# A change to a kernel

A Trainium2 kernel in raw Bass. Each change is traced through the code before it is run; then its result is given, and at the end why.

## The inputs

From the reference program:

~~~python
D_MODEL = 1024
BATCH = 1
SEQ = 256
DEPTH = 2
EPS = 1e-6
ROPE_THETA = 10000.0
D_FF = 2816
GDN_HEADS = 4
GDN_DK = 128
GDN_DV = 128
GDN_CONV = 4
GDN_CHUNK = 64
RET_HEADS = 4
RET_DK = 64
RET_DV = 128
RET_CHUNK = 64
DIL_HEADS = 4
DIL_DH = 128
DIL_PATTERNS = ((128, 1), (512, 4), (2048, 16))
DIFF_HEADS = 4
DIFF_DK = 64
DIFF_DV = 128
Q_BLOCK = 128
GDN_QK_W = GDN_HEADS * GDN_DK
GDN_V_W = GDN_HEADS * GDN_DV
GDN_CONV_W = 2 * GDN_QK_W + GDN_V_W
RET_QK_W = RET_HEADS * RET_DK
RET_V_W = RET_HEADS * RET_DV
IN0_SPLITS = (GDN_CONV_W, GDN_V_W, GDN_HEADS, GDN_HEADS, RET_QK_W, RET_QK_W, RET_V_W, RET_V_W)
IN0_W = sum(IN0_SPLITS)
MIX0_W = GDN_V_W + RET_V_W
DIL_W = DIL_HEADS * DIL_DH
DIFF_QK_W = DIFF_HEADS * 2 * DIFF_DK
DIFF_V_W = DIFF_HEADS * DIFF_DV
IN1_SPLITS = (DIL_W, DIL_W, DIL_W, DIFF_QK_W, DIFF_QK_W, DIFF_V_W)
IN1_W = sum(IN1_SPLITS)
MIX1_W = DIL_W + DIFF_V_W
MEM_LEN = 256
GROUP_WIDTH = D_MODEL // 2
D_MIX = 3 * GROUP_WIDTH
MOBA_HEAD_DIM = 64
def setup_inputs(seed=0):
    out = dict(first_inputs(seed))
    for name, value in second_inputs(seed + 1).items():
        if name != "x":
            out[name + "_2"] = value
    return out
def setup_inputs(seed=0):
    import zlib
    import numpy as np
    out = dict(_drawn_inputs(seed))
    spreads = {}
    factors = {'l0_ffn1_norm': 3.757,
     'l0_gdn_norm': 5.034,
     'l0_ffn2_norm': 6.21,
     'l1_ffn1_norm': 6.699,
     'l1_mix_norm': 3.939,
     'l1_lambda_q1': 5.287,
     'l1_lambda_k1': 7.792,
     'l1_lambda_q2': 4.146,
     'l1_lambda_k2': 7.163,
     'l1_diff_norm': 6.354,
     'l1_ffn2_norm': 8.0,
     'norm_g_2': 4.076,
     'moba_q_norm_2': 8.0,
     'moba_k_norm_2': 8.0,
     'hgrn_lb_logits_2': 3.26,
     'hgrn_o_norm_2': 6.318,
     'mem_norm_g_2': 8.0,
     'mem_q_norm_2': 8.0,
     'mem_k_norm_2': 8.0}
    for name, (base, spread) in spreads.items():
        noise = np.random.default_rng([zlib.crc32(name.encode()), seed]).standard_normal(out[name].shape)
        drawn = base * np.exp(spread * noise) if base else spread * noise
        out[name] = jnp.asarray(drawn.astype(out[name].dtype))
    for name, factor in factors.items():
        out[name] = (out[name] * factor).astype(out[name].dtype)
    return out
~~~

## The kernel

This version passes the check below. Parts that the changes do not touch are left out, as marked.

~~~python
import math
from contextlib import ExitStack
import numpy as np
import concourse.bass as bass
from concourse import mybir
F32 = mybir.dt.float32
F32R = mybir.dt.float32r
I32 = mybir.dt.int32
U32 = mybir.dt.uint32
ALU = mybir.AluOpType
ACT = mybir.ActivationFunctionType
AX = mybir.AxisListType.X
P = 128
SEQ = 256
TILES = SEQ // P
D = 1024
DC = D // P
# ... lines 18 to 22 left out
SLOTS = 3
# ... lines 24 to 38 left out
GAINS = ["ffn0", "mix0", "ffn1", "ffn2", "mix1", "ffn3", "mem0", "final", "pre0", "mem1", "pre1"]
# ... lines 40 to 46 left out
SMALL_W = _at
def tables():
# ... lines 49 to 53 left out
    def swap(n, half, signs=True, width=None):
# ... lines 55 to 60 left out
    def rope(dim):
# ... lines 62 to 64 left out
        return np.tile(np.cos(ang), (reps, 1)).astype(f), np.tile(np.sin(ang), (reps, 1)).astype(f)
# ... lines 66 to 85 left out
    half = 8
# ... lines 87 to 102 left out
    arrays, places = [], []
# ... lines 104 to 108 left out
        arrays.append(np.ascontiguousarray(np.concatenate([np.asarray(a, f) for _, a in s], axis=1)))
# ... lines 110 to 118 left out
PAIRS = DC // 2
# ... lines 120 to 138 left out
def halves(panels):
    out, late = [], []
    panels = panels[:-2] + [p[:2] for p in panels[-2:]]
# ... lines 142 to 162 left out
def late_splits_of(before):
    out = [("dve", "split_lo", (LATE[before][0] - 1,))]
    for n in range(*LATE[before]):
        out += [("act", "split_hi", (n,)), ("dve", "split_lo", (n,))]
    return out
def square_sums(tag):
    return [("pool", "add", (tag, b)) for b in range(1, PAIRS)]
def columns(tag, b):
    return [(e, k, (tag, c)) for c in (2 * b, 2 * b + 1) for e, k in (("act", "x_hi"), ("dve", "x_lo"))]
def norm_steps(tag):
# ... lines 173 to 180 stand in the diff
def panel_steps(name, extra=None, start=0, stop=None):
    return sum(panel_list(name, extra, start, stop), [])
def panel_list(name, extra=None, start=0, stop=None):
    all_ = []
    for k in range(start, N_OF[name] if stop is None else stop):
        out = []
        all_.append(out)
        n = BASE[name] + k
        out.append(("pe", "panel", (name, k)))
        if not name.startswith("out"):
            out.append(("dve" if (name, k) in EVACUATED_BY_DVE else "act", "evacuate", (name, k)))
        late = LATE.get(name, (0, 0))
        if n + SLOTS < PANELS and not late[0] <= n + SLOTS < late[1]:
            out += splits(n + SLOTS)[:1 if n + SLOTS == late[0] - 1 else 2]
        out += (extra or {}).get(k, [])
    return all_
def ffn_tail(f):
# ... lines 198 to 205 stand in the diff
    out += merge([[("pe", "cumsum", ())], [("dve", "gc", ())] + both(("dve", "gap"), ("act", "decay")), both(("dve", "decay_mask"))],
                 rounds(NORM_COLS, [("dq", 0), ("dq", 1), ("dk", 0), ("dk", 1)]))
# ... lines 208 to 259 left out
def late_splits(name):
    n = BASE[name] + N_OF[name]
    return splits(n + 1, n + 2)
def y_splits(l, b):
    return [("act", "y_hi", (l, b)), ("dve", "y_lo", (l, b))]
def splits(*ns):
    return [(e, k, (n,)) for n in ns for e, k in (("act", "split_hi"), ("dve", "split_lo"))]
def row_stats(tag, t):
    return [("act", "sumsq", (tag, t, 0)), ("act", "sumsq", (tag, t, 1)), ("act", "row_rstd", (tag, t))]
def mem_norm(l):
    tag = f"mem{l}"
    return [("pool", "load", (tag,))] + row_stats(tag, 0) + row_stats(tag, 1) + \
        [("dve", "scale", (tag, t)) for t in (0, 1)] + [("pe", "turn_x", (tag, b)) for b in range(PAIRS)]
def all_columns(tag):
    return sum((columns(tag, b) for b in range(PAIRS)), [])
def scaled(tag):
# ... lines 276 to 286 stand in the diff
    for p, (product, evacuate, *late) in enumerate(panel_list("in0", None, 0, 6)):
        out.append(product)
        if p == 0:
            out += [("pe", "norm_sum", ("mix0",)), ("act", "rstd", ("mix0",)), ("pe", "ab_mm", ())]
# ... lines 291 to 297 left out
    out += ffn_steps(1) + ffn_tail(1) + ffn_steps(2) + ffn_tail(2) + norm_steps("mix1") + [("dve", "lam_mul", ())]
    first, second, *others = panel_list("in1", None, 0, 4)
    out += first[:1] + [("pe", "half", ("in1", 1, 0)), ("pe", "norm_sum", ("mix1",)), ("act", "rstd", ("mix1",)), ("pe", "half", ("in1", 1, 1))]
# ... lines 301 to 303 left out
    turns = [s for s in stats if s[1] == "turn_x"]
# ... lines 305 to 343 left out
        for half in range(2):
# ... lines 345 to 354 left out
def at(engine, kind, *args):
    return COUNT_AT[engine, kind, args]
def build(nc, x_in, mem_in, pos_in, panels, gains, small_in, tab0, tab1, tab2, tab3, out):
    with ExitStack() as ctx:
# ... lines 359 to 373 left out
        gain_c = sb("gain_c", [P, DC, len(GAINS)])
        r_b = sb("r_b", [P, SEQ])
        const = sb("const", [P, tab0.shape[1]])
        table = sb("table", [P, TABLE_W])
        small = sb("small", [P, SMALL_W])
# ... lines 379 to 382 left out
        ps = ctx.enter_context(nc.psum_tensor("ps", [P, 8, 512], F32))
        gate_x, silu_buf, g32, up_x = xn[:, 1536:2048], pair[:, 512:1024], pair[:, 1024:1536], pair[:, 1536:2048]
        sq = [pair[:, 0:512], pair[:, 512:1024]]
# ... lines 386 to 396 left out
        def region(a, *shape):
            n = int(np.prod(shape))
            v = work[:, a:a + n]
            if len(shape) == 2:
                return v.rearrange("p (a b) -> p a b", a=shape[0])
            if len(shape) == 3:
                return v.rearrange("p (a b c) -> p a b c", a=shape[0], b=shape[1])
            return v
        def grid(ap, a):
            return ap.rearrange("p (a b) -> p a b", a=a)
# ... lines 407 to 410 left out
        ident = cst("ident")
# ... lines 412 to 461 left out
        half_mean, rstd, sumsq = stat[:, 0:2], stat[:, 2:4], stat[:, 98:102]
# ... lines 463 to 472 left out
        done = {e: sem(f"{e}_done") for e in ("pe", "act", "dve", "pool")}
        pe_done, act_done, dve_done, pool_done = (done[e] for e in ("pe", "act", "dve", "pool"))
        act_chain, dve_chain = sem("act_chain"), sem("dve_chain")
        panel_loaded = [sem(f"panel_loaded_{i}") for i in range(SLOTS)]
        panel_hi, panel_lo, panel_used = sem("panel_hi"), sem("panel_lo"), sem("panel_used")
# ... lines 478 to 480 left out
        first_hi, first_lo = sem("first_hi"), sem("first_lo")
        upper_hi = sem("upper_hi")
        upper_order = [a[0] for e, k, a in ORDER if (e, k) == ("act", "half_hi") and a[1] == 0]
        x_loaded = [sem(f"x_loaded_{b}") for b in range(PAIRS)]
        first_loaded = [[sem(f"first_loaded_{n}_{b}") for b in range(PAIRS - 1)] + [panel_loaded[n]] for n in (0, 1)]
        loads = ["gains", "const"] + [a[0] for e, k, a in ORDER if k == "load"]
        loaded = {n: sem(f"loaded_{n}") for n in loads}
# ... lines 488 to 563 left out
        for k in range(2):
# ... lines 565 to 570 left out
            for l in range(2):
# ... lines 572 to 576 left out
                dest[f"mem{l}", k] = (blocks(km, k), "cols", ACT.Copy)
                dest[f"mem{l}", 2 + k] = (rows(vm, k), "rows", ACT.Copy)
# ... lines 579 to 588 left out
        def sum_bank(tag):
            return 0 if tag.startswith("ffn") else 7
        def rb(n):
            return spread(r_b[:], n)
        def gain_col(tag, c):
            return gain_c[:, c, GAINS.index(tag):GAINS.index(tag) + 1]
        def slot_of(tag, c):
            return (FIRST_SLOT.get(tag, 0) + c) % 12
# ... lines 597 to 609 stand in the diff
            return x[:, c], ("dve", "residual", RESIDUALS[tag], c // 2)
        def back_bank(b):
# ... lines 612 to 623 stand in the diff
        last_use["mem0"] = ("dve", "cn_use", ("ro", 1))
        last_use["mem1"] = ("dve", "cn_use", ("ho0", 1))
        def of(j, const, step):
            return const if j is None else j * step + const
        def steps(engine, handlers):
            for e, kind, args in ORDER:
                if e == engine:
                    handlers[kind](*args)
        def delta_bank(t, i):
            return (0, 1, 2, 3, 6, 7)[3 * t + i]
        def out_block(l, b):
            first = (FIRST_SLOT[f"pre{l}"] + (b if b < 4 else b - 4)) % 12
            return slice(first, first + 2)
# ... lines 637 to 639 left out
        places = {"const": (const[:], tab0), "small": (small[:], small_in),
                  "tab1": (table[:, 0:tab1.shape[1]], tab1), "tab2": (table[:, 0:tab2.shape[1]], tab2),
                  "tab3": (table[:, 0:tab3.shape[1]], tab3),
                  "pos": (positions, pos_in.rearrange("(a n) -> a n", a=1).broadcast_to([P, SEQ])),
                  "mem0": (mem0_rows, mem_in), "mem1": (xn_rows, mem_in)}
        def load_quarter(engine, n, b):
            c = slice(QUARTER * b, QUARTER * b + QUARTER)
# ... lines 647 to 658 stand in the diff
                    return
                sp.wait_ge(panel_lo, g * SLOTS + (s + 1 - SLOTS))
                sp.dma_start(raw[:, s], panels[g * SLOTS + s]).then_inc(panel_loaded[s], 16)
            for s in range(2, SLOTS):
                load_panel(s, 0)
            with sp.Fori(1, PANELS // SLOTS) as g:
                for s in range(SLOTS):
                    load_panel(s, g)
            for s in range(PANELS % SLOTS):
                load_panel(s, PANELS // SLOTS)
        @block.gpsimd
        def _(pool):
            def load(tag):
                if tag == "tab1":
                    pool.wait_ge(panel_used, 2)
                if tag in last_use:
                    pool.wait_ge(done[last_use[tag][0]], at(*last_use[tag]))
                to, of_ = places[tag]
                pool.dma_start(to, of_).then_inc(loaded[tag], 16)
# ... lines 678 to 691 left out
            def add(tag, b):
                pool.wait_ge(act_done, at("act", "sq", tag, b))
# ... lines 694 to 704 left out
        def _(pe):
# ... lines 706 to 711 left out
            def product(slot, bank, form, half, c, first, shared, slots=range(DC)):
                o = ps[:, bank, SEQ * half:SEQ * (half + 1)]
                a = slots[c]
                if form == "cols":
                    l = weight(slot, c, P * half, P, UPW)
                    r = [act_hi[:, a, :], act_lo[:, a, :]]
                else:
                    l = [act_hi[:, a, P * half:P * half + P], act_lo[:, a, P * half:P * half + P]]
                    r = weight(slot, c, 0, UPW, UPW)
                return three(o, l, r, first, c == DC - 1, shared)
            def up(slot, bank, form, n, j=None, step=0, parts=(0, 1), slots=range(DC)):
                pe.wait_ge(panel_lo, of(j, n + 1, step))
                for half in parts:
                    for c in range(DC):
                        ins = product(slot, bank, form, half, c, c == 0, False, slots)
                if parts[-1] == 1:
                    ins.then_inc(panel_used, 1)
            def up_by_column(slot, bank, form, n, tag):
                pe.wait_ge(panel_lo, n + 1)
                if tag.startswith("mem"):
                    pe.wait_ge(dve_done, at("dve", "x_lo", tag, 7 if tag == "mem0" else 3))
                for c in range(DC):
                    pe.wait_ge(dve_done, at("dve", "x_lo", tag, c))
# ... lines 735 to 744 stand in the diff
                        pe.wait_ge(dve_done, at("dve", "x_lo", tag, c))
                    w = [weight(slot, c, P * half, P, UPW) for half in (0, 1)]
                    for half in (0, 1):
# ... lines 748 to 754 stand in the diff
                    for c in range(2):
                        o = ps[:, d // 2, SEQ * (d % 2):SEQ * (d % 2) + SEQ]
                        ins = three(o, weight(slot, c, P * d, P, D), [a[:, c, :] for a in parts],
                                    first and c == 0 and d % 2 == 0, last and c == 1, True)
                    if last and d % 2 and d < DC - 1:
                        ins.then_inc(bank_ready, 1)
                ins.then_inc(panel_used, 1)
            def down_rows(slot, parts, first, last, n):
                pe.wait_ge(panel_lo, n + 1)
                for t in range(TILES):
                    for half in range(2):
                        for c in range(2):
                            l = [a[:, c, P * t:P * t + P] for a in parts]
                            ins = three(ps[:, 2 * t + half], l, weight(slot, c, 512 * half, 512, D),
                                        first and c == 0, last and c == 1)
# ... lines 770 to 780 stand in the diff
                def gate_up(i, j=None):
                    n = b + 3 * i - 1
                    pe.wait_ge(gate_added, of(j, c + i, 2))
                    up_two(n % SLOTS, 4, n, j, 6, slots)
                    pe.wait_ge(up_added, of(j, c + i, 2))
                    up_two((n + 1) % SLOTS, 6, n + 1, j, 6, slots)
                def down_of(i, j=None):
                    n = b + (3 * i + 4 if i < UPS - 1 else 3 * UPS - 1)
# ... lines 789 to 794 stand in the diff
                        gate_up(i, j)
                        down_of(i - 1, j)
                gate_up(UPS - 1)
            def up_first(f):
                n = BASE[f"ffn{f}"] + 1
                up_two(n % SLOTS, 6, n, slots=[slot_of(f"ffn{f}", i) for i in range(DC)])
            def ffn_down(f, i):
                b, c = BASE[f"ffn{f}"], f * UPS
                n = b + (3 * i + 4 if i < UPS - 1 else 3 * UPS - 1)
                pe.wait_ge(gate_ready, c + i + 1)
                down(n % SLOTS, (g_hi[:, i % 2], g_lo[:, i % 2]), i == 0, i == UPS - 1, n)
            def panel(name, k, parts=(0, 1)):
                n = BASE[name] + k
                if name.startswith("out"):
# ... lines 809 to 821 left out
                    (down_rows if name == "out2_1" else down)(n % SLOTS, parts, k == 0, k == N_OF[name] - 1, n)
                else:
                    tag = {"in0": "mix0", "in1": "mix1", "in2_0": "pre0", "in2_1": "pre1"}.get(name, name)
                    if k >= 2:
                        e, *read = evac(name, k - 2)
                        pe.wait_ge(done[e], at(e, *read))
                    elif name.startswith("in2"):
                        pe.wait_ge(act_done, at("act", "evacuate", "mem" + name[-1], k + 2))
                    if k:
                        up(n % SLOTS, bank_of(name, k), dest[name, k][1], n, parts=parts, slots=[slot_of(tag, i) for i in range(DC)])
                    else:
# ... lines 833 to 840 stand in the diff
                        pe.wait_ge(gate_added, 4 * UPS)
                if tag == "mem1":
                    pe.wait_ge(dve_done, at("dve", "gate_out", ("matt0", 1)))
                for i in range(2):
                    for t in range(TILES):
                        a = SEQ * i + P * t
                        ins = pe.transpose(turned(tag, b)[:, a:a + P], rows_of(tag)[:, t, P * (2 * b + i):P * (2 * b + i) + P], ident)
                ins.then_inc(pe_done, 1)
            def turn_back(b):
# ... lines 850 to 853 left out
                for t in range(TILES):
                    for i in range(2):
                        a = SEQ * t + P * i
                        ins = pe.transpose(ps[:, back_bank(b), a:a + P], x[:, 2 * b + i, P * t:P * t + P], ident)
                ins.then_inc(pe_done, 1)
# ... lines 859 to 865 stand in the diff
            def rstd_rows(tag):
                pe.wait_ge(act_done, at("act", "rstd", tag))
                for t in range(TILES):
                    ins = pe.matmul(ps[:, 7, SEQ + t:SEQ + t + 1], r_b[:, P * t:P * t + P], ident[:, 0:1], start=True, stop=True)
                ins.then_inc(pe_done, 1)
            def ab_mm():
                pe.wait_ge(dve_done, at("dve", "wab_lo"))
                for t in range(TILES):
                    for c in range(DC):
                        l = [a[:, c, P * t:P * t + P] for a in (act_hi, act_lo)]
                        ins = three(ps[:, 6, 8 * t:8 * t + 8], l, [w[:, 8 * c:8 * c + 8] for w in (wab_h, wab_l)], c == 0, c == DC - 1)
                ins.then_inc(pe_done, 1)
            def heads(o, lhs, rhs, turn=False):
                for h in range(4):
                    oh = o[:, P * h:P * h + P]
                    ins = pe.transpose(oh, lhs(h), ident) if turn else pe.matmul(oh, lhs(h), rhs(h), start=True, stop=True)
                return ins
            def cumsum():
                pe.wait_ge(dve_done, at("dve", "g"))
                pe.wait_ge(loaded["tab1"], 16)
# ... lines 886 to 980 left out
            def swap(unit):
                values, matrix, _, _, bank, ready = ropes[unit]
                pe.wait_ge(done[ready[0]], at(*ready))
                if rope_index[unit] >= 2:
                    pe.wait_ge(dve_done, at("dve", "rope", rope_list[rope_index[unit] - 2][0]))
                for t_ in ("tab1", "tab2", "tab3"):
                    if unit[0] in {"tab1": ("r64",), "tab2": ("r128", "r64b"), "tab3": ("mq0", "mk0", "mq1", "mk1")}[t_]:
                        pe.wait_ge(loaded[t_], 16)
                if unit[0] == "r64b":
                    pe.wait_ge(dve_done, at("dve", "ropes_scaled"))
                pe.matmul(ps[:, bank], matrix, values, start=True, stop=True).then_inc(pe_done, 1)
            def cn_sum(unit):
                src, ones, _, _, _, _, _, bank, _ = norms[unit]
# ... lines 994 to 1000 left out
                pe.matmul(ps[:, bank], ones, sq[norm_index[unit] % 2], start=True, stop=True).then_inc(pe_done, 1)
            def scores(unit):
                maps, _, _, full, _, _, _, ready = atts[unit]
                pe.wait_ge(done[ready[0]], at(*ready))
# ... lines 1005 to 1010 left out
                for m, (q, k) in enumerate(maps):
                    bank = ps[:, score_bank(unit, m)]
# ... lines 1013 to 1016 left out
            def turn_p(unit):
# ... lines 1018 to 1021 left out
                p, bank = probs[:, i % 2, 0], ps[:, 2 + i % 2]
# ... lines 1023 to 1061 left out
            def hgrn_out(l, g):
                pe.wait_ge(dve_done, at("dve", "level_in", l, 7))
                for i in range(2):
                    h, o = 2 * g + i, ps[:, 6 + g, SEQ * i:SEQ * i + SEQ]
                    v0, v1 = ih[:, 0, P * h:P * h + P], ih[:, 1, P * h:P * h + P]
                    pe.matmul(o[:, 0:P], v0, h_s[:, 0, h], start=True, stop=True)
# ... lines 1068 to 1074 stand in the diff
                         "from_state": from_state, "delta_out": delta_out, "ret_scores": ret_scores, "ret_out": ret_out,
                         "swap": swap, "cn_sum": cn_sum, "scores": scores, "turn_p": turn_p, "attend": attend,
                         "lam_sum": lam_sum, "diagonal": diagonal, "level": level, "hgrn_out": hgrn_out})
        @block.scalar
        def _(act):
# ... lines 1080 to 1084 left out
            def split_hi(n, j=None, step_=0):
                s = n % SLOTS
                act.wait_ge(panel_loaded[s], of(j, 16 * (n // SLOTS + 1), 16 * step_ // SLOTS))
                if n >= SLOTS:
                    act.wait_ge(panel_used, of(j, n - SLOTS + 1, step_))
                nc.scalar.activation(w_hi[:, s], raw[:, s], ACT.Copy).then_inc(panel_hi, 1)
            def half_hi(n, part):
                s, h = n % SLOTS, PANEL // 2
                if part == 0:
                    act.wait_ge(panel_loaded[s], 16 * (n // SLOTS + 1))
                    act.wait_ge(panel_used, n - SLOTS + 1)
# ... lines 1096 to 1103 stand in the diff
                nc.scalar.activation(w_hi[:, n, c], raw[:, n, c], ACT.Copy).then_inc(first_hi if b < PAIRS - 1 else panel_hi, 1)
            def ffn(f):
                b, c = BASE[f"ffn{f}"], f * UPS
# ... lines 1107 to 1123 left out
            def wab_hi():
                act.wait_ge(loaded["small"], 16)
                nc.scalar.activation(wab_h[:], sm("wab", 0, 64), ACT.Copy).then_inc(act_done, 1)
            def sumsq_(tag, t, half):
                act.wait_ge(loaded[tag], 16)
                i, c = 2 * t + half, slice(512 * half, 512 * half + 512)
                step(nc.scalar.activation(mem_squares[tag][:, 512 * i:512 * i + 512], rows_of(tag)[:, t, c], ACT.Square, accum_out=sumsq[:, i:i + 1]))
                if half == 0:
                    step(nc.scalar.activation(half_mean[:, t:t + 1], sumsq[:, i:i + 1], ACT.Copy, bias=EPS, scale=1 / D))
                act.sem_inc(act_done, 1)
            def row_rstd(tag, t):
                step(nc.scalar.activation(rstd[:, t:t + 1], sumsq[:, 2 * t + 1:2 * t + 2], ACT.Ln, bias=half_mean[:, t:t + 1],
# ... lines 1136 to 1156 stand in the diff
                    act.wait_ge(panel_used, BASE["out2_0"] + (2 if c < 4 else 4))
                if tag == "pre0" and c >= 4:
                    act.wait_ge(panel_used, BASE["mem0"] + N_OF["mem0"])
                if tag == "pre1":
                    act.wait_ge(panel_used, BASE["out2_0"] + N_OF["out2_0"] if c < 4 else BASE["mem1"] + N_OF["mem1"])
                nc.scalar.activation(act_hi[:, slot_of(tag, c)], src, ACT.Copy, scale=gain_col(tag, c)).then_inc(act_done, 1)
# ... lines 1163 to 1166 left out
            def evacuate(name, k):
                to, form, func = dest[name, k]
                act.wait_ge(panel_used, BASE[name] + k + 1)
                if name.startswith("in2") and k >= 16:
                    act.wait_ge(dve_done, at("dve", "gap_f" if k < 18 else "q_level", int(name[4]), 7))
                src = grid(ps[:, bank_of(name, k)], 2)
# ... lines 1173 to 1177 left out
                else:
                    nc.scalar.activation(to, src, func).then_inc(act_done, 1)
            def silu(name, k):
                e, *ready = evac(name, k)
                act.wait_ge(done[e], at(e, *ready))
# ... lines 1183 to 1185 left out
            def tap(p):
                act.wait_ge(pool_done, at("pool", "zero"))
                act.wait_ge(loaded["small"], 16)
# ... lines 1189 to 1200 left out
            def ab_exp():
                act.wait_ge(dve_done, at("dve", "ab_scale"))
                nc.scalar.activation(grid(b_exp, 2), grid(ab_s, 2)[:, :, 0:4], ACT.Exp, scale=-1.0).then_inc(act_done, 1)
# ... lines 1204 to 1218 left out
            def copy_back(to, bank, n=4):
                return nc.scalar.activation(to, grid(ps[:, bank], n), ACT.Copy).then_inc(act_done, 1)
# ... lines 1221 to 1241 left out
            def cn_sq(unit):
                src, *_, ready = norms[unit]
                act.wait_ge(done[ready[0]], at(*ready))
# ... lines 1245 to 1247 left out
                nc.scalar.activation(grid(sq[norm_index[unit] % 2], 2), src, ACT.Square).then_inc(act_done, 1)
            def cn_rstd(unit):
                _, _, inv, _, _, _, _, bank, _ = norms[unit]
# ... lines 1251 to 1255 left out
                nc.scalar.activation(rs[i % 2], rs[i % 2], ACT.Exp, scale=-0.5).then_inc(act_done, 1)
# ... lines 1257 to 1275 left out
            def y_hi(l, b):
                act.wait_ge(dve_done, at("dve", "gate_out", (f"moba{l}" if b < 4 else f"matt{l}", b // 2 % 4)))
                act.wait_ge(panel_used, BASE[f"in2_{l}"] + N_OF[f"in2_{l}"])
# ... lines 1279 to 1312 left out
        def _(dve):
# ... lines 1314 to 1321 left out
            def finish(ins):
                finished[0] += 1
                ins.then_inc(dve_done, 1)
                dve.wait_ge(dve_done, finished[0])
            finished = [0]
            def half_lo(n, part):
# ... lines 1328 to 1336 left out
            def first_lo_(n, b):
                c = slice(QUARTER * b, QUARTER * b + QUARTER)
                if b < PAIRS - 1:
                    dve.wait_ge(first_hi, (PAIRS - 1) * n + b + 1)
                else:
                    dve.wait_ge(panel_hi, n + 1)
                tt(w_lo[:, n, c], raw[:, n, c], w_hi[:, n, c].bitcast(F32), ALU.subtract).then_inc(first_lo if b < PAIRS - 1 else panel_lo, 1)
            def split_lo(n, j=None, step_=0):
# ... lines 1345 to 1347 left out
            def ffn(f):
                b, c = BASE[f"ffn{f}"], f * UPS
                def gate_up(i, j=None):
                    n = b + (0 if i == 0 else 3 * i - 1)
                    dve.wait_ge(panel_used, of(j, n + 1, 6))
                    nc.vector.tensor_reduce(grid(gate_x, 2), ps[:, 4:6].rearrange("p b (k n) -> p b n k", k=2), AX, ALU.add).then_inc(gate_added, 1)
                    if i == 0:
                        dve.wait_ge(act_done, at("act", "rstd", f"ffn{f}"))
# ... lines 1356 to 1360 left out
                    dve.wait_ge(panel_used, of(j, n + 2, 6))
# ... lines 1362 to 1371 left out
                    split_lo(n + 4, j, 6)
                def down_of(i, j=None):
                    split_lo(b + (3 * i + 4 if i < UPS - 1 else 3 * UPS - 1) + 3, j, 6)
# ... lines 1375 to 1380 left out
                        down_of(i - 1, j)
                gate_up(UPS - 1)
# ... lines 1383 to 1388 stand in the diff
                else:
                    dve.wait_ge(panel_used, BASE[name] + N_OF[name])
                k = 0.5 if name.startswith("ffn") else 1.0
                c = slice(2 * b, 2 * b + 2)
                finish(stt(x[:, c], grid(ps[:, b], 2), k, x[:, c], ALU.mult, ALU.add))
            def last_rows(t, half):
                if (t, half) != (TILES - 1, 1):
                    dve.wait_ge(bank_ready, 3 * DOWNS.index("out2_1") + 2 * t + half + 1)
                else:
                    dve.wait_ge(panel_used, BASE["out2_1"] + N_OF["out2_1"])
                c = slice(512 * half, 512 * half + 512)
                finish(tt(x_rows[:, t, c], ps[:, 2 * t + half], x_rows[:, t, c], ALU.add))
            def scale(tag, t):
                dve.wait_ge(act_done, at("act", "row_rstd", tag, t))
                finish(ts(rows_of(tag)[:, t], rows_of(tag)[:, t], rstd[:, t:t + 1], None, ALU.mult))
            def final_x(c):
                dve.wait_ge(act_done, at("act", "rstd", "final"))
                finish(stt(x[:, c], x[:, c], gain_col("final", c), r_b[:], ALU.mult, ALU.mult))
            def norm_x(tag, b):
                dve.wait_ge(act_done, at("act", "rstd", tag))
# ... lines 1409 to 1412 left out
            def ropes_scaled():
                dve.wait_ge(loaded["tab2"], 16)
                a, _ = PLACES[2]["cos64"]
                b, _ = PLACES[2]["cos128"]
                tt(grid(table[:, a:a + 512], 2), grid(table[:, a:a + 512], 2), rb(2), ALU.mult)
# ... lines 1418 to 1424 stand in the diff
                to, _, _ = dest[name, k]
                dve.wait_ge(panel_used, BASE[name] + k + 1)
                dve.wait_ge(act_done, at("act", "rstd", "mix0"))
# ... lines 1428 to 1514 left out
            def rope(unit):
                values, _, cos, sin, bank, _ = ropes[unit]
# ... lines 1517 to 1526 left out
            def cn_use(unit):
                src, _, _, k, to, gate, b, _, _ = norms[unit]
# ... lines 1529 to 1537 left out
            def gate_out(unit):
                gate, bank, last = gates[unit]
                dve.wait_ge(pe_done, at("pe", "attend", last))
                src = grid(ps[:, bank], 2)
# ... lines 1542 to 1592 left out
            def angle():
                dve.wait_ge(loaded["pos"], 16)
                dve.wait_ge(loaded["tab3"], 16)
# ... lines 1596 to 1661 left out
            def level_in(l, v):
# ... lines 1663 to 1666 left out
                    for t in range(TILES):
                        ins = nc.vector.copy_predicated(h_s[:, t], mask.bitcast(U32), grid(ps[:, 2 * (v % 2) + t], 4))
# ... lines 1669 to 1675 stand in the diff
                          "conv": conv, "ab": ab, "g": g, "gc": gc_, "gap": gap, "decay_mask": decay_mask, "q_decayed": q_decayed,
                          "v_beta": v_beta_, "k_decayed": k_decayed, "a_low": a_low_, "base16": base16, "pow2_a": pow2_a,
# ... lines 1678 to 1682 left out
def kernel(**inputs):
    import concourse.bacc as bacc
    from concourse.bass_utils import run_bass_kernel_spmd as run
    a = {k: np.asarray(v) for k, v in inputs.items()}
    def up(w, cols):
        return [w[:, c:c + UPW].reshape(DC, P, UPW).transpose(1, 0, 2).reshape(P, PANEL) for c in cols]
    def down(w, order=None):
        return [w[2 * P * r:2 * P * (r + 1)].reshape(2, P, D).transpose(1, 0, 2).reshape(P, PANEL)
                for r in order or range(w.shape[0] // (2 * P))]
    def ffn(name):
# ... lines 1693 to 1706 left out
    panels = np.stack(stream)
    gains = np.stack([a["l0_ffn1_norm"], a["l0_mix_norm"], a["l0_ffn2_norm"], a["l1_ffn1_norm"], a["l1_mix_norm"],
                      a["l1_ffn2_norm"], a["mem_norm_g_2"][0], a["final_norm"], a["norm_g_2"][0], a["mem_norm_g_2"][1],
                      a["norm_g_2"][1]])
    small = np.zeros((P, SMALL_W), np.float32)
    def put(name, v):
        at_, n = SMALL[name]
        small[:v.shape[0], at_:at_ + n] = v
    put("conv", a["l0_conv_w"].reshape(4, 12, P).transpose(2, 1, 0).reshape(P, 48))
    put("wab", a["l0_w_in"][:, 2048:2056].reshape(DC, P, 8).transpose(1, 0, 2).reshape(P, 64))
    put("alog", np.broadcast_to(a["l0_a_log"], (P, 4)))
    put("dt", np.broadcast_to(a["l0_dt_bias"], (P, 4)))
    put("gdn", a["l0_gdn_norm"][:, None])
    put("diff", a["l1_diff_norm"][:, None])
    put("lam", np.stack([a["l1_lambda_q1"], a["l1_lambda_q2"], a["l1_lambda_k1"], a["l1_lambda_k2"]], axis=1))
    put("lb", a["hgrn_lb_logits_2"].reshape(2, 4, P).transpose(2, 0, 1).reshape(P, 8))
    for l in range(2):
        put(f"mq{l}", np.tile(a["moba_q_norm_2"][l], 2)[:, None])
        put(f"mk{l}", np.tile(a["moba_k_norm_2"][l], 2)[:, None])
        put(f"sq{l}", a["mem_q_norm_2"][l][:, None])
        put(f"sk{l}", a["mem_k_norm_2"][l][:, None])
# ... lines 1728 to 1737 stand in the diff
    out = nc.dram_tensor("out", (P, TILES, D), F32, kind="ExternalOutput").ap()
    build(nc, **aps, out=out)
    r = run(nc, [arrays], core_ids=[0])
    got = np.asarray(r.results[0]["out"])
    return got.transpose(1, 0, 2).reshape(1, SEQ, D)
~~~

## The check

Each version is built for the chip and then run in the instruction-level simulator with its race detector on. The run must end, and the outputs must be finite and agree with the reference within bounds. A version can fail by a data race, a semaphore race, a deadlock, NaN or inf, wrong values, a read of memory that it has not written, or a refusal by the build. The simulator fills memory that was never written with NaN and refuses most reads of bytes that still belong to an earlier tile.

## Change 1, to the kernel above

~~~diff
--- before.py
+++ after.py
@@ -173,8 +173,7 @@
     before = RESIDUALS.get(tag)
     out = []
     for b in range(PAIRS):
-        if before:
-            out.append(("dve", "residual", (before, b)))
+        out.append(("dve", "residual", (before, b)) if before else ("dve", "keep_x", (b,)))
         out += columns(tag, b) + [("act", "sq", (tag, b))]
     out += square_sums(tag)
     return out + (late_splits_of(before) if before else [])
@@ -198,8 +197,8 @@
     return [("pe", "ffn_down", (f, UPS - 2)), ("act", "split_hi", (BASE[f"ffn{f}"] + N_OF["ffn0"] + 1,)), ("pe", "ffn_down", (f, UPS - 1))]
 def ffn_steps(f):
     tag = f"ffn{f}"
-    return norm_steps(tag) + ([("pe", "gate_first", (f,)), ("pe", "up_first", (f,)), ("pe", "norm_sum", (tag,))] if f == 0 else
-                              [("pe", "gate_first", (f,)), ("pe", "norm_sum", (tag,)), ("pe", "up_first", (f,))]) + [("pe", "ffn", (f,)), ("act", "rstd", (tag,)), ("act", "ffn", (f,)), ("dve", "ffn", (f,))]
+    return norm_steps(tag) + ([("pe", "up_first", (f,)), ("pe", "norm_sum", (tag,))] if f == 0 else
+                              [("pe", "gate_first", (f, b)) for b in range(PAIRS)] + [("pe", "norm_sum", (tag,)), ("pe", "up_first", (f,))]) + [("pe", "ffn", (f,)), ("act", "rstd", (tag,)), ("act", "ffn", (f,)), ("dve", "ffn", (f,))]
 def delta_rounds():
     both = lambda *steps: [(e, k, (*a, t)) for t in range(TILES) for e, k, *a in steps]
     out = [[("act", "softplus", ()), ("dve", "g", ())]]
@@ -276,11 +275,13 @@
     return sum(([("dve", "norm_x", (tag, b))] + columns(tag, b) for b in range(PAIRS)), [])
 def order():
     out = [("pool", "load", ("small",)), ("pool", "zero", ()), ("act", "load_x", ()), ("act", "logs", ())]
+    out += [("pe", "turn_gains", ()), ("dve", "gain_cols", ())] + [("pe", "turn_x", ("ffn0", b)) for b in range(3)]
+    out += [("pe", "gate_first", (0, 0)), ("pe", "turn_x", ("ffn0", 3))] + [("pe", "gate_first", (0, b)) for b in range(1, PAIRS)]
     for b in range(PAIRS):
-        out += [("act", "first_hi", (0, b)), ("dve", "first_lo", (0, b))] + columns("ffn0", b)
+        out += columns("ffn0", b) + [("act", "first_hi", (0, b)), ("dve", "first_lo", (0, b))]
     for b in range(PAIRS):
         out += [("act", "first_hi", (1, b)), ("dve", "first_lo", (1, b))] + ([("act", "sq", ("ffn0", b - 1))] if b else [])
-    out += splits(2) + [("act", "sq", ("ffn0", PAIRS - 1))]
+    out += [("dve", "keep_x", (0,))] + splits(2) + [("act", "sq", ("ffn0", PAIRS - 1))] + [("dve", "keep_x", (b,)) for b in range(1, PAIRS)]
     out += square_sums("ffn0") + [("pool", "load", ("tab1",)), ("act", "wab_hi", ()), ("dve", "wab_lo", ())]
     out += [s for s in ffn_steps(0) if s[1] in UNCOUNTED or s[1] in ("norm_sum", "rstd")] + ffn_tail(0)
     out += norm_steps("mix0")
@@ -597,13 +598,11 @@
         def turned(tag, b):
             if tag == "mem0":
                 return ps[:, 4 + b % 2]
-            return ps[:, 4 + b]
+            return ps[:, (0 if tag == "ffn0" else 4) + b]
         def rows_of(tag):
             return mem0_rows if tag == "mem0" else xn_rows
         def column_of(tag, c):
-            if tag == "ffn0":
-                return x[:, c], None
-            if tag.startswith("mem"):
+            if tag == "ffn0" or tag.startswith("mem"):
                 return turned(tag, c // 2)[:, SEQ * (c % 2):SEQ * (c % 2) + SEQ], ("pe", "turn_x", tag, c // 2)
             if tag.startswith("pre"):
                 return xn_cols[:, c], ("dve", "norm_x", tag, c // 2)
@@ -612,12 +611,13 @@
             return bank_of("in2_1", b)
         def squared(tag, b):
             if tag == "ffn0":
-                return x[:, 2 * b:2 * b + 2], None
+                return grid(ps[:, b], 2), ("pe", "turn_x", "ffn0", b)
             if tag == "pre0":
                 return x[:, 2 * b:2 * b + 2], ("dve", "final_x", 2 * b + 1)
             return x[:, 2 * b:2 * b + 2], ("dve", "residual", RESIDUALS[tag], b)
         xn_rows = xn[:, :].rearrange("p (t d) -> p t d", t=TILES)
         xn_cols = xn[:, :].rearrange("p (c t) -> p c t", c=DC)
+        gain_rows = region(14384, D)[0:len(GAINS), :]
         last_use = {}
         last_use["tab2"] = ("dve", "cn_use", ("ro", 1))
         last_use["tab3"] = last_use["pos"] = ("dve", "gate_out", ("dil", 1))
@@ -647,12 +647,10 @@
             engine.dma_start(raw[:, n, c], panels[n][:, c]).then_inc(first_loaded[n][b], 16)
         @block.sync
         def _(sp):
-            sp.dma_start(gain_c[:], gains).then_inc(loaded["gains"], 16)
-            for b in range(PAIRS):
-                load_quarter(sp, 0, b)
             sp.dma_start(const[:], tab0).then_inc(loaded["const"], 16)
-            for b in range(PAIRS):
-                load_quarter(sp, 1, b)
+            for n in (0, 1):
+                for b in range(PAIRS):
+                    load_quarter(sp, n, b)
             def load_panel(s, g):
                 if isinstance(g, int) and g == 0:
                     sp.dma_start(raw[:, s], panels[s]).then_inc(panel_loaded[s], 16)
@@ -735,10 +733,10 @@
                     for half in (0, 1):
                         ins = product(slot, bank, form, half, c, c == 0 and half == 0, True, [slot_of(tag, i) for i in range(DC)])
                 ins.then_inc(panel_used, 1)
-            def up_two(slot, bank, n, j=None, step=0, slots=range(DC), tag=None):
+            def up_two(slot, bank, n, j=None, step=0, slots=range(DC), tag=None, columns=range(DC)):
                 if n > 1:
                     pe.wait_ge(panel_lo, of(j, n + 1, step))
-                for c in range(DC):
+                for c in columns:
                     if n < 2 and c % 2 == 0:
                         pe.wait_ge(first_lo if c < DC - 2 else panel_lo, 3 * n + c // 2 + 1 if c < DC - 2 else n + 1)
                     if tag:
@@ -748,7 +746,8 @@
                         pe.matmul(grid(ps[:, bank + half], 2), w[half][0], act_two[:, slots[c]], start=c == 0, stop=False)
                     for half in (0, 1):
                         ins = pe.matmul(ps[:, bank + half, 0:SEQ], w[half][1], act_hi[:, slots[c]], start=False, stop=c == DC - 1)
-                ins.then_inc(panel_used, 1)
+                if columns[-1] == DC - 1:
+                    ins.then_inc(panel_used, 1)
             def down(slot, parts, first, last, n, j=None, step=0):
                 pe.wait_ge(panel_lo, of(j, n + 1, step))
                 for d in range(DC):
@@ -770,11 +769,11 @@
                         if last and (t, half) != (TILES - 1, 1):
                             ins.then_inc(bank_ready, 1)
                 ins.then_inc(panel_used, 1)
-            def gate_first(f):
+            def gate_first(f, b):
                 n = BASE[f"ffn{f}"]
-                if f == 3:
+                if f == 3 and b == 0:
                     pe.wait_ge(dve_done, at("dve", "x_lo", "mem0", 3))
-                up_two(n % SLOTS, 4, n, slots=[slot_of(f"ffn{f}", i) for i in range(DC)], tag=f"ffn{f}")
+                up_two(n % SLOTS, 4, n, slots=[slot_of(f"ffn{f}", i) for i in range(DC)], tag=f"ffn{f}", columns=(2 * b, 2 * b + 1))
             def ffn(f):
                 b, c = BASE[f"ffn{f}"], f * UPS
                 slots = [slot_of(f"ffn{f}", i) for i in range(DC)]
@@ -789,6 +788,8 @@
                     pe.wait_ge(gate_ready, of(j, c + i + 1, 2))
                     down(n % SLOTS, (g_hi[:, i % 2], g_lo[:, i % 2]), i == 0, i == UPS - 1, n, j, 6)
                 gate_up(1)
+                if f == 0:
+                    pe.wait_ge(dve_done, at("dve", "keep_x", PAIRS - 1))
                 down_of(0)
                 with pe.Fori(0, (UPS - 3) // 2) as j:
                     for i in (2, 3):
@@ -833,8 +834,18 @@
                         up_by_column(n % SLOTS, bank_of(name, k), dest[name, k][1], n, tag)
             def half_panel(name, k, half):
                 panel(name, k, (half,))
+            def turn_gains():
+                pe.wait_ge(loaded["const"], 16)
+                pe.wait_ge(loaded["gains"], 16)
+                n = len(GAINS)
+                for c in range(DC):
+                    ins = pe.transpose(ps[:, 7, n * c:n * c + n], gain_rows[:, P * c:P * c + P], ident[0:n, 0:n])
+                ins.then_inc(pe_done, 1)
             def turn_x(tag, b):
-                pe.wait_ge(dve_done, at("dve", "scale", tag, 1))
+                if tag == "ffn0":
+                    pe.wait_ge(x_loaded[b], 16)
+                else:
+                    pe.wait_ge(dve_done, at("dve", "scale", tag, 1))
                 if tag == "mem0":
                     pe.wait_ge(dve_done, at("dve", "x_lo", tag, 2 * b - 3) if b >= 2 else at("dve", "gate_out", ("dil", 1)))
                     if b >= 2:
@@ -859,7 +870,7 @@
             def norm_sum(tag):
                 pe.wait_ge(pool_done, at("pool", "add", tag, PAIRS - 1))
                 if tag == "ffn0":
-                    pe.wait_ge(loaded["const"], 16)
+                    pe.wait_ge(dve_done, at("dve", "keep_x", 0))
                 o = ps[:, sum_bank(tag), 0:SEQ]
                 pe.matmul(o, cst("ones"), pair[:, 0:SEQ], start=True, stop=False)
                 pe.matmul(o, cst("ones"), pair[:, SEQ:2 * SEQ], start=False, stop=True).then_inc(pe_done, 1)
@@ -1068,7 +1079,7 @@
                     pe.matmul(o[:, P:SEQ], v0, h_s01[:, h], start=True, stop=False)
                     ins = pe.matmul(o[:, P:SEQ], v1, h_s[:, 1, h], start=False, stop=True)
                 ins.then_inc(pe_done, 1)
-            steps("pe", {"ffn": ffn, "up_first": up_first, "ffn_down": ffn_down, "panel": panel, "half": half_panel, "gate_first": gate_first, "turn_x": turn_x,
+            steps("pe", {"ffn": ffn, "up_first": up_first, "ffn_down": ffn_down, "panel": panel, "half": half_panel, "gate_first": gate_first, "turn_gains": turn_gains, "turn_x": turn_x,
                          "turn_back": turn_back, "norm_sum": norm_sum, "rstd_rows": rstd_rows, "ab_mm": ab_mm, "cumsum": cumsum, "turn_v": turn_v,
                          "turn_k": turn_k, "kk": kk, "turn_a": turn_a, "pow2": pow2, "pow4": pow4, "pow8": pow8, "pow16": pow16,
                          "turn_m": turn_m, "kq": kq, "double_y": double_y, "double": double, "u": u, "state": state_mm,
@@ -1096,8 +1107,10 @@
                 c = slice(h * part, h * part + h)
                 nc.scalar.activation(w_hi[:, s, c], raw[:, s, c], ACT.Copy).then_inc(panel_hi if part else upper_hi, 1)
             def load_x():
+                act.dma_start(gain_rows, gains).then_inc(loaded["gains"], 16)
                 for b in range(PAIRS):
-                    act.dma_start(x[:, 2 * b:2 * b + 2], x_in[:, 2 * b:2 * b + 2]).then_inc(x_loaded[b], 16)
+                    c = slice(SEQ * b, SEQ * b + SEQ)
+                    act.dma_start(xn_rows[:, :, c], x_in[:, :, c]).then_inc(x_loaded[b], 16)
             def first_hi_(n, b):
                 c = slice(QUARTER * b, QUARTER * b + QUARTER)
                 act.wait_ge(first_loaded[n][b], 16)
@@ -1136,21 +1149,20 @@
                                           scale=1 / D))
                 nc.scalar.activation(rstd[:, t:t + 1], rstd[:, t:t + 1], ACT.Exp, scale=-0.5).then_inc(act_done, 1)
             def sq_(tag, b):
-                src, made = squared(tag, b)
-                if made:
-                    act.wait_ge(done[made[0]], at(*made))
+                src, (e, *ready) = squared(tag, b)
+                act.wait_ge(done[e], at(e, *ready))
+                if tag == "ffn0":
+                    act.wait_ge(dve_done, at("dve", "x_lo", tag, 2 * b + 1))
                 nc.scalar.activation(grid(pair[:, 512 * b:512 * b + 512], 2), src, ACT.Square).then_inc(act_done, 1)
             def rstd_(tag):
                 act.wait_ge(pe_done, at("pe", "norm_sum", tag))
                 step(nc.scalar.activation(r_b[:], ps[:, sum_bank(tag), 0:SEQ], ACT.Ln, bias=cst("eps"), scale=1 / D))
                 nc.scalar.activation(r_b[:], r_b[:], ACT.Exp, scale=-0.5).then_inc(act_done, 1)
             def x_hi(tag, c):
-                src, made = column_of(tag, c)
-                if made:
-                    act.wait_ge(done[made[0]], at(*made))
-                else:
-                    act.wait_ge(loaded["gains"], 16)
-                    act.wait_ge(x_loaded[c // 2], 16)
+                src, (e, *ready) = column_of(tag, c)
+                act.wait_ge(done[e], at(e, *ready))
+                if tag == "ffn0":
+                    act.wait_ge(dve_done, at("dve", "gain_cols"))
                 if tag == "mem0" and c >= 4:
                     act.wait_ge(panel_used, BASE["ffn3"] + 3 * UPS - 2)
                 if tag == "mem1":
@@ -1383,6 +1395,12 @@
             def wab_lo():
                 dve.wait_ge(act_done, at("act", "wab_hi"))
                 finish(tt(wab_l[:], sm("wab", 0, 64), wab_h[:].bitcast(F32), ALU.subtract))
+            def gain_cols():
+                dve.wait_ge(pe_done, at("pe", "turn_gains"))
+                finish(nc.vector.tensor_copy(gain_c[:], grid(ps[:, 7, 0:DC * len(GAINS)], DC)))
+            def keep_x(b):
+                dve.wait_ge(act_done, at("act", "sq", "ffn0", b))
+                finish(nc.vector.tensor_copy(x[:, 2 * b:2 * b + 2], grid(ps[:, b], 2)))
             def residual(name, b):
                 if b < PAIRS - 1:
                     dve.wait_ge(bank_ready, 3 * DOWNS.index(name) + b + 1)
@@ -1418,7 +1436,7 @@
                 finish(tt(grid(table[:, b:b + 512], 2), grid(table[:, b:b + 512], 2), rb(2), ALU.mult))
             def x_lo(tag, c):
                 src, _ = column_of(tag, c)
-                dve.wait_ge(act_done, at("act", "x_hi", tag, c | 1 if tag.startswith("mem") else c))
+                dve.wait_ge(act_done, at("act", "x_hi", tag, c | 1 if tag == "ffn0" or tag.startswith("mem") else c))
                 s = slot_of(tag, c)
                 finish(stt(act_lo[:, s], src, gain_col(tag, c), act_hi[:, s].bitcast(F32), ALU.mult, ALU.subtract))
             def evacuate(name, k):
@@ -1669,7 +1687,7 @@
                 else:
                     ins = nc.vector.tensor_copy(h_s01, grid(ps[:, 2], 4))
                 finish(ins)
-            steps("dve", {"first_lo": first_lo_, "half_lo": half_lo, "split_lo": split_lo, "ffn": ffn, "wab_lo": wab_lo,
+            steps("dve", {"first_lo": first_lo_, "half_lo": half_lo, "split_lo": split_lo, "ffn": ffn, "wab_lo": wab_lo, "gain_cols": gain_cols, "keep_x": keep_x,
                           "residual": residual, "last_rows": last_rows, "scale": scale, "final_x": final_x, "norm_x": norm_x,
                           "rstd_cols": rstd_cols, "ropes_scaled": ropes_scaled, "x_lo": x_lo, "evacuate": evacuate,
                           "ab_scale": ab_scale,
@@ -1728,10 +1746,8 @@
         put(f"ho{l}", a["hgrn_o_norm_2"][l][:, None])
     def tiles(v):
         return np.ascontiguousarray(v.reshape(TILES, P, D).transpose(1, 0, 2))
-    def turned(v):
-        return np.ascontiguousarray(v.reshape(SEQ, DC, P).transpose(2, 1, 0))
-    arrays = {"x_in": turned(a["x"]), "mem_in": tiles(a["mem_2"]), "pos_in": np.ascontiguousarray(a["positions_2"].reshape(SEQ)),
-              "panels": panels, "gains": np.ascontiguousarray(gains.reshape(-1, DC, P).transpose(2, 1, 0)), "small_in": small}
+    arrays = {"x_in": tiles(a["x"]), "mem_in": tiles(a["mem_2"]), "pos_in": np.ascontiguousarray(a["positions_2"].reshape(SEQ)),
+              "panels": panels, "gains": gains, "small_in": small}
     arrays.update({f"tab{i}": t for i, t in enumerate(TABLES)})
     nc = bacc.Bacc("TRN2", target_bir_lowering=False, num_devices=1)
     aps = {k: nc.dram_tensor(k, v.shape, mybir.dt.from_np(v.dtype), kind="ExternalInput").ap() for k, v in arrays.items()}
~~~

### Trace

1. The hunks, in order.
 - `norm_steps`: emits `keep_x` when a tag has no residual.
 - `ffn_steps`: `gate_first` takes `(f, b)`; f=0 loses its copy here.
 - `order`: adds `turn_gains`, `gain_cols`, four `turn_x("ffn0", b)`, split `gate_first`, and `keep_x`; columns now precede `first_hi`.
 - `turned`, `column_of`, `squared`: ffn0 reads PSUM banks 0..3; `gain_rows` is work columns 14384..15407, 11 partitions.
 - sync: the gains DMA goes and const is first.
 - `up_two`, `gate_first`: column subsets on banks 4 and 5.
 - `ffn`, `turn_gains`, `turn_x`, `norm_sum`: new waits; gains use bank 7.
 - ACT: gains and x are DMAed (x into `xn_rows`); `sq_`, `x_hi` waits.
 - DVE: `gain_cols`, `keep_x`, `x_lo` wait on `c | 1`.
 - Host: `x_in` becomes token tiles, `gains` stays (11, 1024).

2. Counting. Does `at` agree with the increments? `turn_gains` and each `turn_x` do one `ins.then_inc(pe_done, 1)`; `gain_cols` and `keep_x` each call `finish` once. `gate_first` increments only `panel_used`; it used to survive the filter `s[1] in UNCOUNTED or s[1] in ("norm_sum", "rstd")`, so it is uncounted. The filter drops the `keep_x` steps that `ffn_steps(0)` now generates, so each `("dve", "keep_x", (b,))` occurs once among the printed lines.

3. Layout of x. `x_in` is [128, 2, 1024], with token = 128t + p. The DMA for b fills `xn_rows[:, :, 256b:256b+256]`; `turn_x` reads columns `P * (2 * b + i)`, that is 256b and 256b+128. For b=3 these are 768 and 896, inside 768..1023. Output lands at `SEQ * i + P * t`, so half i of bank b is column 2b+i with 256 tokens, which is what `column_of` slices and `keep_x` copies through `grid(ps[:, b], 2)`.

4. Layout of gains. For c, `gain_rows[:, 128c:128c+128]` is [11, 128] and the identity is [11, 11]; the output is [128, 11] at 11c, ending at 88 of 512. `grid(..., DC)` gives [128, 8, 11], the shape of `gain_c`, with value gains[n, 128c+p]. The old host transform gave the same element. Operands are fp32 and both start at partition 0. PSUM is read by VectorE, which is legal.

5. Deadlock at the start? ACT runs `x_hi` 0,1, `first_hi(0,0)`, `x_hi` 2,3, and so on. DVE runs `gain_cols`, `x_lo` 0,1, `first_lo(0,0)`, and so on. PE runs gains, turns 0..2, `gate_first(0,0)`, turn 3, then the rest. `gate_first(0,0)` needs x_lo 0,1 and `first_lo >= 1`; these need only turn 0, gain_cols and quarter loads. `x_lo(6)` needs `x_hi(7)`, which needs turn 3; turn 3 is issued after `gate_first(0,0)`, whose needs lie before x_hi 6 on ACT. No cycle. Middle trip: `gate_first(0,1)` waits for `first_lo >= 2` and x_lo 2,3. Last: c=6 waits for `panel_lo >= 1`, raised by `first_lo(0,3)`, after x_lo 6,7.

6. Tail of the start. ACT: first_hi(1,0), first_hi(1,1), sq 0, first_hi(1,2), sq 1, first_hi(1,3), sq 2, split_hi 2, sq 3. DVE: first_lo(1,0..3), keep_x 0, split_lo 2, keep_x 1..3. Each wait points at something earlier on the other queue: keep_x 0 at sq 0, split_lo 2 at split_hi 2, keep_x 3 at sq 3. `sq` b needs x_lo 2b+1, long past.

7. ACT against DVE on one bank. The Trainium skill's PSUM page says two engines on the same bank and quadrant collide even when both read. Bank 0: PE transposes, then x_hi 0 and 1 after `turn_x`; x_lo 0 waits for x_hi 1 because of `c | 1`; sq 0 waits for x_lo 1; keep_x 0 waits for sq 0. One engine at a time. Banks 1 to 3 repeat it.

8. Does PE write a bank still being read? `norm_sum("ffn0")` writes bank 0 and waits on `at("dve", "keep_x", 0)`. Its dropped `const` wait is covered by `turn_gains` earlier on the PE queue. ACT's read of `eps` follows through `pe_done`. The down products write banks 0..3; `down_of(0)` stands behind `pe.wait_ge(dve_done, at("dve", "keep_x", PAIRS - 1))`, the first down product of f=0. Bank 7: `up_first` waits for a first_lo that follows `gain_cols` on DVE, and `finish` made DVE wait for the copy. Ordered.

9. Accumulation over split columns. Banks 4 and 5 get `start=c == 0` once, in b=0, and no other call writes them until c=7; turn 3 writes bank 3. `first_mm` clears only its own bank. `if columns[-1] == DC - 1` raises `panel_used` only for b=3, so panel 0 still counts once. With the default `range(DC)` the last element is 7, so other callers increment as before. For f=1..3 four calls replace one, and the f=3 wait precedes b=0.

10. Reuse of xn. `gate_x` is xn 1536..2047, which overlaps raw x rows of t=1. DVE writes it in `ffn`, after `x_lo(7)`, which waited for ACT's x_hi 7, which waited for turn 3. ACT itself waited for `turn_x` 3. The transposes are finished for both engines. The mem loads come far later.

11. x itself. The removed waits on `x_loaded` and `loaded["gains"]` in `x_hi` are replaced by `turn_x` (waits `x_loaded[b]`) and by `turn_gains` then `gain_cols`. `x` is now first written by keep_x 0..3, and its first read is the residual, later on DVE after `finish`. Later `gain_col` readers follow gain_cols on DVE or its wait on ACT.

12. `gain_rows` in `work`. Could early writers, `pool zero` above all, or the width of `work` conflict with columns 14384..15407? The allocation and the address of the zeroed buffer are left out, so nothing is concluded. Its reader is the transpose set, complete before gain_cols; printed work after gain_cols inherits that order.

13. `x_lo` takes one PSUM tensor, one scalar from SBUF and one SBUF tensor, so the limit of one PSUM tensor input holds. DMA targets are SBUF, and the `x_in` slices match [128, 2, 256].

14. Forecast: no fault follows from the printed lines. The riskiest new access is the down products over banks 0..3 while x still lives there; the wait on the last `keep_x` closes it. The remaining doubt is the placement of `gain_rows`. A pass is expected.

Verdict before the run: it passes the check (chance of passing: 84 in 100).

### Result

The version passed the check. It also gave the right result on a Trainium2 chip.

## Why change 1 passed

A near version failed with a data race:

~~~text
PsumBankConflict: PSUM bank conflict (core 0): Activation READ(ps) and the earlier DVE READ(ps) both use PSUM bank 1, partitions 0-31, and nothing orders them: the earlier instruction is DVE instruction #6 and engine Activation is only synchronized with DVE instructions through #4.
[cut]
~~~

From that version to this one:

~~~diff
--- before.py
+++ after.py
@@ -1152,4 +1152,6 @@
                 src, (e, *ready) = squared(tag, b)
                 act.wait_ge(done[e], at(e, *ready))
+                if tag == "ffn0":
+                    act.wait_ge(dve_done, at("dve", "x_lo", tag, 2 * b + 1))
                 nc.scalar.activation(grid(pair[:, 512 * b:512 * b + 512], 2), src, ACT.Square).then_inc(act_done, 1)
             def rstd_(tag):
@@ -1398,5 +1400,5 @@
                 finish(nc.vector.tensor_copy(gain_c[:], grid(ps[:, 7, 0:DC * len(GAINS)], DC)))
             def keep_x(b):
-                dve.wait_ge(act_done, at("act", "x_hi", "ffn0", 2 * b + 1))
+                dve.wait_ge(act_done, at("act", "sq", "ffn0", b))
                 finish(nc.vector.tensor_copy(x[:, 2 * b:2 * b + 2], grid(ps[:, b], 2)))
             def residual(name, b):
~~~

The change makes PSUM banks 0 to 3 the home of x for ffn0, read by ScalarE (`x_hi`, `sq`) and by VectorE (`x_lo`, `keep_x`). The PSUM page states that two engines on one bank and quadrant collide even when both read, and the checker enforces the same rule.

The easiest break was between these readers. In the passing version they form one chain per bank: `x_lo` waits for `x_hi` of `c | 1`, `sq_` waits for `at("dve", "x_lo", tag, 2 * b + 1)`, and `keep_x` waits for `at("act", "sq", "ffn0", b)`.

The near version had no `x_lo` wait in `sq_`, and `keep_x` waited only for `x_hi`. Its message names bank 1, an Activation read against DVE instruction #6, with ACT synchronized only through #4. Likely the pair is `sq` of b=1 and `x_lo` of c=3. ScalarE's last printed DVE dependence before that `sq` need not reach `x_lo` 3. The second differing line orders `keep_x` after `sq`; the cut message does not show whether that pair was also reported.

PE's later writes are held by the `keep_x` waits in `norm_sum` (bank 0) and before `down_of(0)`.

The trace in hindsight. Step 7 decided it: it chained `x_hi`, `x_lo`, `sq` and `keep_x` per bank, and the near run shows the race when the `x_lo` to `sq` link of that chain is missing. Step 8 closed PE's writes with the two `keep_x` waits. The counts recomputed hold: 11 × 8 = 88 gain columns, and 1024 columns from 14384 end at column 15407. Step 12 left the place of `gain_rows` in `work` open because the allocation is left out; the pass settles it for the simulator, and the correct chip result agrees.

To carry over. When a value shared by ScalarE and VectorE moves from SBUF into PSUM, check that every pair of their accesses to one bank and quadrant is ordered, reads against reads included.
